# A change to a kernel

A Trainium2 kernel in raw Bass. Each change is traced through the code before it is run; then its result is given, and at the end why.

## The inputs

From the reference program:

~~~python
D_MODEL = 1024
BATCH = 1
SEQ = 512
DEPTH = 1
CHUNK = 64
Q_BLOCK = 128
HEAD_DIM = 64
N_HEADS_SB = 8
N_HEADS_FOX = 8
D_SB = N_HEADS_SB * HEAD_DIM
D_FOX = N_HEADS_FOX * HEAD_DIM
N_BRANCH = 2
IN_SIZES = (D_SB, D_SB, D_SB, D_SB,
            D_FOX, D_FOX, D_FOX, D_FOX,
            N_HEADS_FOX,
            N_BRANCH * D_MODEL)
D_IN = sum(IN_SIZES)
EPS = 1e-6
NEG_BIG = -1e30
QBLK = 128
MEM_LEN = 256
POOL_WIDTH = D_MODEL // 4
POOL_GROUPS = 4
POOL_GDIM = POOL_WIDTH // POOL_GROUPS
POOL_WINDOWS = (2, 4, 8, 16)
RWKV_WIDTH = D_MODEL // 4
RWKV_HEAD = 64
RWKV_HEADS = RWKV_WIDTH // RWKV_HEAD
D_DECAY_LORA = 64
D_AAA_LORA = 64
D_GATE_LORA = 128
RWKV_COLS = 3 * RWKV_WIDTH + D_DECAY_LORA + D_AAA_LORA + D_GATE_LORA
RWKV_SPLITS = tuple(int(i) for i in np.cumsum(
    [RWKV_WIDTH, RWKV_WIDTH, RWKV_WIDTH, D_DECAY_LORA, D_AAA_LORA]))
RWKV_GN_EPS = 64e-5
DIFF_WIDTH = D_MODEL // 2
DIFF_HEADS = 4
DIFF_VDIM = DIFF_WIDTH // DIFF_HEADS
XA_HEADS = 4
def setup_inputs(seed=0):
    out = dict(first_inputs(seed))
    for name, value in second_inputs(seed + 1).items():
        if name != "x":
            out[name + "_2"] = value
    return out
def setup_inputs(seed=0):
    import zlib
    import numpy as np
    out = dict(_drawn_inputs(seed))
    spreads = {}
    factors = {'norm_g': 5.339,
     'b_gate': 8.0,
     'mix_norm_g_2': 2.917,
     'pool_scale_2': 7.451,
     'rwkv_w2_2': 6.956,
     'rwkv_a0_2': 5.845,
     'rwkv_k_k_2': 6.152,
     'rwkv_k_a_2': 4.048,
     'rwkv_ln_w_2': 8.0,
     'rwkv_ln_b_2': 8.0,
     'diff_q_norm_2': 6.779,
     'diff_k_norm_2': 6.87,
     'diff_lk1_2': 4.647,
     'diff_lk2_2': 5.248,
     'diff_subln_2': 5.928,
     'xa_norm_g_2': 8.0,
     'mem_norm_g_2': 8.0,
     'xa_q_norm_2': 8.0,
     'xa_k_norm_2': 8.0,
     'ffn_norm_g_2': 12.575,
     'ffn_conv_b_2': 17.718}
    for name, (base, spread) in spreads.items():
        noise = np.random.default_rng([zlib.crc32(name.encode()), seed]).standard_normal(out[name].shape)
        drawn = base * np.exp(spread * noise) if base else spread * noise
        out[name] = __import__('jax').numpy.asarray(drawn.astype(out[name].dtype))
    for name, factor in factors.items():
        out[name] = (out[name] * factor).astype(out[name].dtype)
    return out
~~~

## The kernel

This version passes the check below. Parts that the changes do not touch are left out, as marked.

~~~python
from contextlib import ExitStack
import numpy as np
import concourse.bass as bass
from concourse import mybir
F32 = mybir.dt.float32
F32R = mybir.dt.float32r
BF16 = mybir.dt.bfloat16
ACT = mybir.ActivationFunctionType
ALU = mybir.AluOpType
P = 128
T = 512
D = 1024
KD = D // P
NB = T // P
HEAD = 64
HEADS = 8
FFN = 2816
KF = FFN // P
# ... lines 19 to 28 left out
CHUNK = 64
# ... lines 30 to 39 left out
HI = 2
# ... lines 41 to 48 left out
UP_PLAIN = 3
UP = 2 * (KF // 2 - UP_PLAIN)
STREAM = 63 + 2 * UP_PLAIN
DOWN_K = KF // 2
DOWN_N = T // 2
DOWN_PAIRS = KD // 2
DOWN_W = DOWN_K * P
A11, A12, A21, A22 = range(4)
S1, S2, S3, S4 = range(4)
FORMS = 7
P1, R5, P3, P6, R7, Q4, P2 = range(FORMS)
DOWN = FORMS * DOWN_PAIRS
DOWN_RAW, DOWN_HI = 5, 4
KH, TH = KD // 2, T // 2
UP_W = KH * P
UP_STEPS = [[(c, f) for c, fs in ((i, (P1, R5)), (i - 1, (Q4, P3)), (i, (R7, P6, P2))) if 0 <= c < UP for f in fs]
            for i in range(UP + 1)]
UP_STEPS[UP - 1] = [(c, f) for c, fs in ((UP - 1, (P1, R5, R7, P6)), (UP - 2, (Q4, P3)), (UP - 1, (P2,))) for f in fs]
UP_SEQ = [piece for step in UP_STEPS for piece in step]
UP_N = len(UP_SEQ)
UP_PAIRS = UP_N // 2
PAIR_RAW, PAIR_HI = 6, 4
# ... lines 71 to 76 stand in the diff
MADE = [key for m in range(2 * UP_PLAIN, KF) for key in [("gact", m)] + [("T1", k) for k in second_of_first(m)]] + \
    [(t, g) for t in ("T2", "T3", "T4") for g in range(4)]
GROUPS = ((0, 3), (3, 6), (6, 9), (9, 11))
PARAM_COLS = {}
_at = 0
for _n, _c in (("c", 8), ("b_ada", 24), ("norm_g", 8), ("b_gate", 16), ("final_g", 8), ("mix_g", 8),
               ("pool_scale", 2), ("mu", 8), ("w0", 2), ("a0", 2), ("k_k", 2), ("k_a", 2), ("r_k", 2),
               ("ln_w", 2), ("ln_b", 2), ("dq_g", 1), ("dk_g", 1), ("lq", 2), ("lk", 2), ("subln", 1),
               ("xa_g", 8), ("mem_g", 8), ("xq_g", 2), ("xk_g", 2), ("ffn_g", 8), ("conv_w", 66),
               ("conv_b", 22), ("b_forget", 1), ("lora", 256), ("g2", 256), ("pool_w", 256)):
# ... lines 87 to 140 left out
def build(nc, x_in, mem_in, params_in, consts_in, ada_in, stream_in, with_f_in, down_in, up_in, out, x2_kept, kx_kept, vx_kept, nF_kept, sums_kept, up_sums):
    with ExitStack() as ctx:
        sems = {}
        def sem(name):
            if name not in sems:
                sems[name] = ctx.enter_context(nc.semaphore(name))
            return sems[name]
        class Ring:
# ... lines 149 to 152 left out
            def use(self, banks):
                self.banks = banks
                self.turn = 0
# ... lines 156 to 166 left out
            def full(self, eng, key):
                eng.wait_ge(self.filled, self.ids[key][0] + 1)
                return bank[self.ids[key][1]]
            def out(self, key):
                return moved[self.ids[key][1]]
            def wait_out(self, eng, key):
                eng.wait_ge(moved[self.ids[key][1]], self.ids[key][2])
# ... lines 174 to 184 left out
            def full(self, eng, key):
                eng.wait_ge(self.filled, self.ids[key][0] + 1)
                return two_banks[self.ids[key][1]]
# ... lines 188 to 196 left out
        def sb_both(name, *dims):
            with nc.sbuf_tensor(name, [P, int(np.prod(dims))], F32) as plain:
# ... lines 199 to 206 left out
        xres = sb("xres", KD, T)
        h_raw, h_lo = sb_both("h", KD, T)
        h_high, h_hi = sb_both("h_high", KD, T)
        sums = sb("sums", 4, T)
        sq, acc, rms = sums[:, 0:2, :], sums[:, 2, :], sums[:, 3, :]
# ... lines 212 to 218 left out
        with nc.sbuf_tensor("arena", [P, ARENA], F32) as arena:
# ... lines 220 to 224 left out
        def at_r(name, a, *dims):
            n = int(np.prod(dims))
            assert a + n <= ARENA, (a, n)
            with ExitStack() as held:
                if a:
                    held.enter_context(nc.sbuf_tensor(name + "_below", [P, a], F32))
                part = held.enter_context(nc.sbuf_tensor(name, [P, n], F32R))
            return view(part[:, :], dims)
        def par(name, j=0, n=1):
            a = PARAM_COLS[name][0] + j
            return params[:, a:a + n]
# ... lines 236 to 246 left out
        def ones(n, rows=P):
# ... lines 248 to 255 left out
        qb, kb, vb = at(6144, 4, T), at(8192, 4, T), at(10240, 4, T)
# ... lines 257 to 318 left out
        first_raw, first_lo = at(KF * T, DOWN_K, DOWN_N), at_r("first_low", KF * T, DOWN_K, DOWN_N)
        SPARE = KF * T + 2 * quad
        second_lo = at_r("second_low", SPARE, DOWN_K, DOWN_N)
        t_hi = [at_r("t0_high", KF * T + quad, DOWN_K, DOWN_N), at_r("t1_high", SPARE + quad, DOWN_K, DOWN_N)]
# ... lines 323 to 325 left out
        q11, q12, q21, q22 = (quarter(gact_raw, i, n) for i in range(2) for n in range(2))
        l11, l12, l21, l22 = (quarter(gact_lo, i, n) for i in range(2) for n in range(2))
        form_raw = [q11, q11, q22, q11, q12, first_raw, q21]
        form_lo = [first_lo, second_lo, l22, l11, l12, first_lo, l21]
# ... lines 330 to 337 left out
        th_raw = [h11, ts_raw[0], h22, ts_raw[1], h12, ts_raw[2], h21]
        th_lo = [hl11, ts_lo[0], hl22, ts_lo[1], hl12, ts_lo[2], hl21]
        th_hi = [hh11, ts_hi[0], hh22, ts_hi[1], hh12, ts_hi[2], hh21]
        kept1, kept2, kept3 = ([sums[:, i, TH * p:TH * (p + 1)] for p in range(2)] for i in range(3))
        conv_in = at(SPARE + KH * TH * 6, 3, T + 2)
# ... lines 343 to 349 left out
        M = Ring("main", [0, 1, 2, 3])
# ... lines 351 to 362 left out
        chunk_end = []
# ... lines 364 to 395 left out
        UP_BANK = {P1: 0, P6: 0, R5: 1, P3: 1, R7: 2, Q4: 2, P2: 3}
        def up_bank_no(c, f):
            return 4 * (1 - c % 2) + UP_BANK[f]
        def up_bank(c, f):
            return bank[up_bank_no(c, f)][:, 0:TH]
        def up_tile(c, half):
# ... lines 402 to 410 stand in the diff
        def split_at(f, g):
            return g + 1 if f == 0 else DOWN_K + len(GROUPS) * (f - 1) + g + 1
        DOWN_SLOT = [1, 2, 0, 3, 4]
        DOWN_FREE = [104, 108, UP_N, UP_N, UP_N]
        DOWN_HI_SLOT = [1, 0, 2, 3]
        DOWN_HI_FREE = [108, UP_N, UP_N, UP_N]
        FROM_POOL = tuple(i for i in range(DOWN) if i % DOWN_PAIRS == 0)
# ... lines 418 to 425 left out
        def down_hi(i):
            s = DOWN_HI_SLOT[i % DOWN_HI]
            return slot_of(w_hi, s, DOWN_W) if s < HI else h_slots[2][s - HI][:, 0:DOWN_W]
# ... lines 429 to 458 left out
        def _(pe):
# ... lines 460 to 655 left out
            def side(i):
                tile, part = divmod(i, 2)
                key, m = ("vb", tile) if tile < 4 else ("zb", tile - 4) if tile < 8 else ("g", tile - 8)
# ... lines 659 to 797 left out
            def products(o, col, lhs, rhs, signal=None):
                for c in range(NB):
                    for hh, p in QUADS:
                        rows, tok = slice(HEAD * hh, HEAD * (hh + 1)), slice(P * c + CHUNK * p, P * c + CHUNK * (p + 1))
                        mm(o[hh][CHUNK * p:CHUNK * (p + 1), col + CHUNK * c:col + CHUNK * (c + 1)], lhs[rows, tok],
                           rhs[rows, tok], True, True, signal if (c, hh, p) == (NB - 1, 1, 0) else None)
            def squared(o, lhs, rhs, signal):
                for c in range(NB):
                    for hh, p in QUADS:
                        rows, col = slice(CHUNK * p, CHUNK * (p + 1)), 256 * hh + CHUNK * c
# ... lines 808 to 813 left out
            def crossed(o, col, parts, signal=None, first=lambda c: True, skip=False):
                for c in range(NB):
                    for n, (lhs, rhs) in enumerate(parts):
                        for hh, p in QUADS:
                            rows = slice(CHUNK * p, CHUNK * (p + 1))
# ... lines 819 to 821 left out
            def twisted(o, col, lhs, rhs, outward, signal=None):
                for c in range(NB):
                    for hh, p in ((0, 0), (0, 1), (1, 1 - outward), (1, outward)):
                        near, far = slice(CHUNK * p, CHUNK * (p + 1)), slice(CHUNK * (p ^ hh), CHUNK * ((p ^ hh) + 1))
                        rows, cols = (near, far) if outward else (far, near)
# ... lines 827 to 902 left out
            for c in range(1, NCH):
# ... lines 904 to 908 left out
                if c < NCH - 1:
                    o = C[1].take(pe, ("S", c))
                    for j in range(2):
                        for hh in range(2):
                            rows = slice(HEAD * hh, HEAD * (hh + 1))
# ... lines 914 to 917 left out
                for j in range(2):
                    for hh in range(2):
                        rows = slice(HEAD * hh, HEAD * (hh + 1))
# ... lines 921 to 928 left out
            def mixed_in(pair, first, last):
                if first == 0:
# ... lines 931 to 933 left out
                    pe.wait_ge(sem("weights_split"), PIECES * len(chunk_end))
                slot, hi, lo = mixed_banks[pair][0:3]
                for mi in range(2):
                    o, cols = mixed_banks[pair][3 + mi], slice(P * mi, P * (mi + 1))
                    for n in range(first, last):
                        k = MIX_ORDER[n]
                        if k in POOL_SPLITS:
                            pe.wait_ge(sem("heads_split"), POOL_SPLITS.index(k) + 1)
                        else:
                            pe.wait_ge(sem("mixers_split"), MIX_SPLITS.index(k) + 1)
# ... lines 944 to 1002 left out
                    project("xq", 1, KD, h, T, first=KD - 1)
                if i == 4:
                    head_sum(XA_HEADS - 1)
# ... lines 1006 to 1012 stand in the diff
                    for mi in range(2):
                        o = M.take(pe, ("up", 2 * j + mi, half))
                        for k in range(KD):
# ... lines 1016 to 1024 left out
                    chunk_end[-1] = ("up", 2 * j + 1, half)
            M.use([4, 5, 6, 7, 0, 1, 2, 3])
            for n, (c, f) in enumerate(UP_SEQ):
                if f == P6:
                    pe.wait_ge(sem("up_copied"), 2 * c + 1)
                elif f == Q4:
                    pe.wait_ge(sem("product_moved"), moved_at(c, SUM3))
                elif f == P3:
                    pe.wait_ge(sem("product_moved"), moved_at(c, C22))
                elif c < 2:
                    M.take(pe, ("up", c, f, "bank"))
                elif f == P1:
                    pe.wait_ge(sem("up_copied"), 2 * (c - 2) + 2)
                else:
                    pe.wait_ge(sem("product_moved"), moved_at(c - 2, {R5: C12, R7: C21, P2: C11}[f]))
                q = n // 2
                if q in PAIRS_POOL:
                    pe.wait_ge(sem("piece_low_pool"), 2 * PAIRS_POOL.index(q) + n % 2 + 1)
                elif n % 2 == 0:
                    pe.wait_ge(sem("piece_low"), PAIRS_DVE.index(q) + 1)
                if c == 0:
                    pe.wait_ge(sem("token_split"), T_ORDER.index(f) + 1)
                whi, wlo = (piece_of(v, n).rearrange("p (k n) -> p k n", k=KH) for v in (pair_hi, pair_lo))
                o = up_bank(c, f)
                for k in range(KH):
# ... lines 1050 to 1053 left out
                    mm(o, wlo[:, k, :], right[0], False, last, sem("product_done") if last else None, skip=True)
            for i in range(DOWN):
                f, p = down_form(i)
                if f in DOWN_BEFORE:
                    pe.wait_ge(sem("product_moved"), MOVED_UP + DOWN_PAIRS * DOWN_BEFORE[f] + p + 1)
                else:
                    pe.wait_ge(sem("product_moved"), moved_at(UP - 2 + f, C12))
                o = down_bank(i)
                whi, wlo = (v(i).rearrange("p (k n) -> p k n", k=DOWN_K) for v in (down_hi, down_lo))
                for k in range(DOWN_K):
# ... lines 1064 to 1066 left out
                    elif i in FROM_POOL and k % 3 == 0:
                        pe.wait_ge(sem("piece_low_pool"), 2 * len(PAIRS_POOL) + len(GROUPS) * FROM_POOL.index(i) + g + 1)
                    if p == 0 and f == 0:
                        pe.wait_ge(sem("forms_split"), split_at(f, k))
                    elif p == 0 and k % 3 == 0:
                        pe.wait_ge(sem("forms_split"), split_at(f, g))
# ... lines 1073 to 1076 left out
                    mm(o, wlo[:, k, :], right[0], False, last, sem("product_done") if last else None, skip=True)
            assert len(chunk_end) == STREAM
        @block.scalar
        def _(act):
            links = [0]
            def link(ins):
                links[0] += 1
                ins.then_inc(sem("act_link"), 1)
                act.wait_ge(sem("act_link"), links[0])
            chunks = [0]
            def full(key):
                return (F if key in F.ids else M).full(act, key)
# ... lines 1089 to 1113 left out
                    act.wait_ge(sem("product_done"), 2 * (q - PAIR_HI) + 2)
# ... lines 1115 to 1117 left out
                act.wait_ge(sem("product_done"), DOWN_HI_FREE[i] if i < DOWN_HI else UP_N + i - DOWN_HI + 1)
# ... lines 1119 to 1177 left out
            def first_high(first, last):
                for k in range(first, last):
                    act.wait_ge(sem("h_raw"), k + 1)
# ... lines 1181 to 1232 left out
            def silu(tag, m):
# ... lines 1234 to 1239 left out
                link(nc.scalar.activation(e, gated[tag][:, m, :], ACT.Exp, scale=-1.0))
# ... lines 1241 to 1253 left out
            for m in range(4):
                move(("qa", m), qa[:, m, :], scale=HEAD ** -0.5)
                split_after(m)
            for _ in range(2):
# ... lines 1258 to 1263 stand in the diff
            act.wait_ge(sem("keys_kept"), 32)
            for m in range(4):
                silu("a", m)
            for m in range(4):
# ... lines 1268 to 1273 left out
                .then_inc(M.out("f"), 1)
            M.wait_out(act, "f")
            link(nc.scalar.activation(fa, fx, ACT.Abs))
            link(nc.scalar.activation(fa, fa, ACT.Exp, scale=-1.0))
# ... lines 1278 to 1283 stand in the diff
                    c, half = divmod(m, 2)
                    move(("vb", m), vb[:, 2 * half:2 * half + 2, 256 * c:256 * (c + 1)],
                         lambda o: o.rearrange("p (b n) -> p b n", b=2), F)
                else:
                    move(("zb", m - 4), gated["b"][:, m - 4, :], None, F)
            def stick_step(i):
                if i % 2 == 0 and 2 <= i <= N:
                    side_out(i // 2 - 1)
                if i < N:
# ... lines 1293 to 1297 left out
                    link(nc.scalar.activation(e, o[:, :, 0:end], ACT.Abs))
                    link(nc.scalar.activation(e, e, ACT.Exp, scale=-1.0))
# ... lines 1300 to 1358 left out
            for i in range(2 * N + LAG):
                if i < N + 2:
                    stick_step(i)
                if i == N + 1:
                    act.wait_ge(sem("silu"), 8)
                    act.dma_start(nF_bc[1], nF_kept[2:4, :].partition_broadcast(P)).then_inc(sem("nF1_loaded"), 16)
                if i >= N:
# ... lines 1366 to 1371 stand in the diff
            for _ in range(2):
                split_weights()
            for m in range(KD):
                act.wait_ge(sem("merged_raw"), m + 1)
# ... lines 1376 to 1378 left out
            def between_blocks(k):
                act.wait_ge(sem("h_raw"), KD + k + 1)
                high(h_hi[:, k, :], h_raw[:, k, :], sem("h_hi"))
                split_after(k)
            squares(2, xres, T, lambda k: M.wait_out(act, ("wo", k)), between_blocks)
            act.dma_start(at(MIX_AT, DIFF_COL - MIX_COL), consts_in[:, MIX_COL:DIFF_COL]).then_inc(sem("mix_loaded"), 16)
# ... lines 1385 to 1390 stand in the diff
                for key, dst, bias, power in (("rw", decay[j], npar("w0", j), con("neg_half")),
                                              ("ra", avec[j], npar("a0", j), 0.0)):
                    o = M.full(act, (key, j))
                    nc.scalar.activation(dst, o, ACT.Exp, scale=-1.0, bias=bias).then_inc(M.out((key, j)), 1)
# ... lines 1395 to 1464 left out
            for i, nat in enumerate((vnat, knat, bnat, anat)):
                move(("nat", 0, i), nat[0], four)
            dq_inverse(7)
            for i, nat in enumerate((vnat, knat, bnat, anat)):
                move(("nat", 1, i), nat[1], four)
# ... lines 1470 to 1475 stand in the diff
            def dv_out(first, last):
                for i in range(first, last):
                    c, b = divmod(i, NB)
# ... lines 1479 to 1554 left out
            act.dma_start(xres, x2_kept).then_inc(sem("x2_back"), 16)
# ... lines 1556 to 1577 left out
            def before_queries(k):
                act.wait_ge(sem("h_raw"), 2 * KD + k + 1)
                high(h_hi[:, k, :], h_raw[:, k, :], sem("h_hi"))
                if k != 1:
                    split_after(k)
            squares(4, xres, T, lambda k: M.wait_out(act, ("wo2", k)), before_queries)
# ... lines 1584 to 1627 left out
            def before_ffn(k):
                act.wait_ge(sem("h_raw"), 3 * KD + k + 1)
                high(hf_hi[k], hf_raw[:, k, :], sem("h_hi"))
                split_after(k)
            squares(5, xres, T, lambda k: M.wait_out(act, ("xo", k)), before_ffn)
            inverse_rms(5, T)
            nc.scalar.preload_act_table_set("gelu_and_others")
            def gelu(m):
                act.wait_ge(sem("conv"), m + 1)
                nc.scalar.activation(gact_raw[:, m, :], gact_raw[:, m, :], ACT.Gelu).then_inc(sem("gelu"), 1)
            def first_high_of(m):
                if m < DOWN_K:
                    if m < 2 * UP_PLAIN:
                        M.wait_out(act, ("up", m, 1))
                    else:
# ... lines 1643 to 1649 stand in the diff
                act.wait_ge(sem("product_done"), up_at(c, f))
                if c >= 2:
                    act.wait_ge(sem("product_moved"), moved_at(c - 2, C11 if f == P1 else C12))
                to = kept1 if f == P1 else kept2
# ... lines 1654 to 1676 stand in the diff
                for c, f in step:
                    if n and UP_SEQ[n - 1][1] in (P1, P6):
                        keep(*UP_SEQ[n - 1])
                    if n % 2 == 0:
# ... lines 1681 to 1683 left out
                    if i == 0:
                        if f == P2:
                            for m in range(4, 6):
                                first_high_of(m)
                    elif i % 2 == 1:
                        if f == (R7 if i < UP - 1 else P2):
                            tap(up_tile(i - 1, 0))
                        if f == (P6 if i < UP - 1 else P2):
                            tap(up_tile(i - 1, 1))
                    else:
                        if f == (P1 if i < UP else Q4):
                            gelu(up_tile(i - 2, 0))
# ... lines 1696 to 1704 left out
            def form_high(f):
                act.wait_ge(sem("product_done"), UP_N + DOWN_PAIRS * (f - 1))
                for g, (first, last) in enumerate(GROUPS):
                    act.wait_ge(sem("forms_made"), {R5: made_at("T1", DOWN_K - 1), P6: made_at("T2", g), R7: made_at("T3", g),
                                                    Q4: made_at("T4", g)}.get(f, made_at("gact", KF - 1)))
                    high(t_hi[f % 2][:, first:last, :], form_raw[f][:, first:last, :], sem("forms_hi"))
# ... lines 1711 to 1718 left out
        def _(dve):
            links = [0]
            tt, ts, stt = nc.vector.tensor_tensor, nc.vector.tensor_scalar, nc.vector.scalar_tensor_tensor
            def link(ins):
                links[0] += 1
                ins.then_inc(sem("dve_link"), 1)
                dve.wait_ge(sem("dve_link"), links[0])
# ... lines 1726 to 1736 left out
            def low(lo, raw, hi, done):
                return tt(lo, raw, hi.bitcast(F32), ALU.subtract).then_inc(done, 1)
# ... lines 1739 to 1743 left out
            def low_h(n, k, lo, raw, hi):
                dve.wait_ge(sem("h_hi"), KD * n + k + 1)
                low(lo[:, k, :], raw[:, k, :], hi[:, k, :], sem("h_ready"))
            dve.wait_ge(sem("params_loaded"), 16)
            ts(nparams[:, :], params[:, 0:NCOLS], -1.0, None, ALU.mult).then_inc(sem("negated"), 1)
            tt(small[:, 0:2], par("lq", 0, 2), par("lk", 0, 2), ALU.mult).then_inc(sem("lam_products"), 1)
# ... lines 1750 to 1752 left out
            for k in range(KD):
                dve.wait_ge(sem("memory_hi"), k + 1)
                stt(memn_lo[:, k, :], mem_raw[:, k, :], par("mem_g", k), memn_hi[:, k, :].bitcast(F32),
                    ALU.mult, ALU.subtract).then_inc(sem("memory_ready"), 1)
            for k in range(KD):
                add_square(0, k, MEM)
            def keys_out(first, last):
                for m in range(first, last):
                    o = M.full(dve, ("kx", m))
                    tt(kx0[:, m, :], o[:, 0:MEM], rms[:, 0:MEM], ALU.mult).then_inc(M.out(("kx", m)), 1)
# ... lines 1763 to 1797 left out
                        .then_inc(sem("h_raw"), 1)
# ... lines 1799 to 1928 left out
                    ts(h_raw[:, m, :], xres[:, m, :], gmix[:, m:m + 1], None, ALU.mult).then_inc(sem("h_raw"), 1)
# ... lines 1930 to 1986 left out
            for j in range(2):
# ... lines 1988 to 1997 left out
                for part in range(2):
                    rows = slice(64 * part, 64 * part + 64)
# ... lines 2000 to 2124 left out
            for j in range(2):
                o = MEANS.full(dve, ("ymean", j))
                tt(tA[j], tA[j], o, ALU.subtract).then_inc(MEANS.out(("ymean", j)), 1)
# ... lines 2128 to 2135 left out
            for n, k in enumerate(MIX_SPLITS):
                dve.wait_ge(sem("mixers_hi"), len(POOL_SPLITS) + n + 1)
                low(mix_lo[k], ycat03[:, k, :] if k < 4 else mix_raw[k - 4], mix_hi[k], sem("mixers_split"))
            dve.wait_ge(sem("x2_back"), 16)
            def queries_input(m):
                if m < KD:
                    M.wait_out(dve, ("wo2", m))
                    ts(h_raw[:, m, :], xres[:, m, :], par("xa_g", m), None, ALU.mult).then_inc(sem("h_raw"), 1)
# ... lines 2144 to 2156 left out
            def query_out(m):
# ... lines 2158 to 2160 left out
                tt(qx[:, m, :], o, rms[:, :], ALU.mult).then_inc(M.out(("xq", m)), 1)
# ... lines 2162 to 2167 left out
            def memory_weights(n):
                if 0 <= n < N:
# ... lines 2170 to 2172 left out
                    ts(w, w, small[:, 14 + n % 3:15 + n % 3], None, ALU.mult).then_inc(sem("xa_w"), 1)
            def memory_step(i):
# ... lines 2175 to 2185 left out
                for n in (i - 5, i - 6):
                    if 0 <= n < N and n % NB == NB - 1:
                        m = 2 * (n // NB) + i - 5 - n
                        dve.wait_ge(sem("xa_hi"), m + 1)
                        low(ox_lo[m // 4][:, m % 4, :], ox_raw[m // 4][:, m % 4, :], ox_hi[:, m, :], sem("xa_split"))
# ... lines 2191 to 2201 left out
            def ffn_input(m):
                if m < KD:
                    M.wait_out(dve, ("xo", m))
                    ts(hf_raw[:, m, :], xres[:, m, :], par("ffn_g", m), None, ALU.mult).then_inc(sem("h_raw"), 1)
                if m >= 1:
                    dve.wait_ge(sem("h_hi"), 3 * KD + m)
                    low(hf_lo[:, m - 1, :], hf_raw[:, m - 1, :], hf_hi[m - 1], sem("h_ready"))
# ... lines 2209 to 2225 stand in the diff
                dve.wait_ge(sem("gelu"), m + 1)
                link(tt(gact_raw[:, m, :], gact_raw[:, m, :], rms[:, :], ALU.mult))
                o = M.full(dve, ("up", m, 1))
                tt(gact_raw[:, m, :], o, gact_raw[:, m, :], ALU.mult).then_inc(M.out(("up", m, 1)), 1)
            def first_form(m):
                if m < DOWN_K:
                    dve.wait_ge(sem("forms_hi"), m + 1)
                    low(form_lo[0][:, m, :], q11[:, m, :], t_hi[0][:, m, :], sem("forms_split"))
                for k in second_of_first(m):
                    dve.wait_ge(sem("forms_split"), split_at(0, k))
                    tt(q11[:, k, :], q11[:, k, :], q12[:, k, :], ALU.subtract).then_inc(sem("forms_made"), 1)
            def low_pair(q):
                if q in PAIRS_DVE:
                    dve.wait_ge(sem("piece_hi"), q + 1)
                    low(pair_lo(q), pair_raw(q), pair_hi(q), sem("piece_low"))
            def to_tile(c, half, side):
                cols = slice(TH * side, TH * (side + 1))
                m = up_tile(c, half)
                return other[:, half, cols] if c % 2 else conv_in[:, m % 3, 2:T + 2][:, cols]
            def down_low(i):
# ... lines 2246 to 2268 stand in the diff
                    dve.wait_ge(sem("gelu"), m + 1)
                    if half == 0:
                        dve.wait_ge(sem("product_moved"), moved_at(c, C12))
# ... lines 2272 to 2281 stand in the diff
            dve.wait_ge(sem("token_made"), KD + 2)
            stt(ts_raw[1], h22, -1.0, ts_raw[0], ALU.mult, ALU.subtract).then_inc(sem("token_made"), 1)
            dve.wait_ge(sem("token_made"), KD + 3)
            tt(ts_raw[2], h21, ts_raw[1], ALU.add).then_inc(sem("token_made"), 1)
# ... lines 2286 to 2305 stand in the diff
            n = 0
            for i, step in enumerate(UP_STEPS):
                for c, f in step:
                    if n:
# ... lines 2310 to 2326 stand in the diff
            up_out(UP_N - 1)
            down_low(1)
            gact_out(UP - 1)
            def tile_of(p, half, first=0, last=T):
                return xres[:, 2 * p + half, first:last]
            def to_output(v, o, op):
                return tt(v, v, o, op)
            def down_out(i):
                f, p = down_form(i)
                dve.wait_ge(sem("product_done"), UP_N + i + 1)
                if f:
                    dve.wait_ge(sem("product_moved"), MOVED_UP + i - DOWN_PAIRS + 1)
# ... lines 2339 to 2343 left out
                if f == P6:
                    to_output(c12, o, ALU.add)
                    both = tile_of(p, 1).rearrange("q (a n) -> q a n", a=2)
                    ins = to_output(both, o.unsqueeze(1).broadcast_to([P, 2, DOWN_N]), ALU.subtract)
                else:
                    c, op = {P1: (c11, ALU.add), R5: (c22, ALU.subtract), P3: (c12, ALU.add), R7: (c22, ALU.add),
                             Q4: (c21, ALU.add), P2: (c11, ALU.add)}[f]
                    ins = to_output(c, o, op)
                ins.then_inc(sem("product_moved"), 1)
            for i in range(DOWN):
                f, g = down_form(i + DOWN_PAIRS)
                if i:
                    down_out(i - 1)
# ... lines 2357 to 2380 stand in the diff
            def low_weights(first, last):
                for c in range(first, last):
                    n = width_of(c) // PIECES
                    for i in range(PIECES):
                        cols = slice(n * i, n * (i + 1))
                        pool.wait_ge(sem("weights_hi"), PIECES * c + i + 1)
                        nc.gpsimd.tensor_tensor(lo_of(c)[:, cols], raw_of(c)[:, cols], hi_of(c)[:, cols].bitcast(F32),
# ... lines 2388 to 2397 stand in the diff
                    pool.dma_start(sums_kept[to, p], down_in[what, p], accum_op=ALU.add, max_dma_last_dim=4 * DOWN_W)\
                        .then_inc(sem("sums_added"), 16)
            def add_up(to, what, copied):
                pool.wait_ge(sem("sums_copied"), 16 * copied)
                for p in range(DOWN_PAIRS):
# ... lines 2403 to 2435 stand in the diff
            for j in range(2):
# ... lines 2437 to 2443 stand in the diff
                for j in range(2):
                    if lv == 1:
                        pool.wait_ge(sem(f"A_moved{j}"), 1)
# ... lines 2447 to 2449 left out
            for n, k in enumerate(POOL_SPLITS):
                if n == len(POOL_SPLITS) - 1:
                    low_weights(core, core + 1)
                pool.wait_ge(sem("mixers_hi"), n + 1)
# ... lines 2454 to 2460 stand in the diff
            ins.then_inc(sem("conv_zero"), 1)
            low_weights(up + HI, STREAM)
            for q in PAIRS_POOL:
                pool.wait_ge(sem("piece_hi"), q + 1)
                for n in (2 * q, 2 * q + 1):
                    nc.gpsimd.tensor_tensor(piece_of(pair_lo, n), piece_of(pair_raw, n), piece_of(pair_hi, n).bitcast(F32),
                                            ALU.subtract).then_inc(sem("piece_low_pool"), 1)
            for i in FROM_POOL:
                pool.wait_ge(sem("piece_hi"), UP_PAIRS + i + 1)
                for first, last in GROUPS:
                    cols = slice(P * first, P * last)
                    nc.gpsimd.tensor_tensor(down_lo(i)[:, cols], down_raw(i)[:, cols], down_hi(i)[:, cols].bitcast(F32),
                                            ALU.subtract).then_inc(sem("piece_low_pool"), 1)
        @block.sync
        def _(sp):
# ... lines 2476 to 2501 left out
            sp.dma_start(xres[:, :, :], x_in).then_inc(sem("x_loaded"), 16)
# ... lines 2503 to 2528 left out
            sp.wait_ge(sem("sums_added"), 8 * 16 * DOWN_PAIRS)
            for n, (c, f) in enumerate(UP_SEQ):
                q = n // 2
                if n % 2 == 0:
# ... lines 2533 to 2535 left out
                    else:
                        sp.wait_ge(sem("product_done"), 2 * (q - PAIR_RAW) + 2)
                sp.dma_start(piece_of(pair_raw, n), up_from[f][c]).then_inc(pair_loaded(q)[0], 16)
            down_from = [down_in[A11], sums_kept[S1], sums_kept[S4], sums_kept[S2], sums_kept[S3], down_in[A22], down_in[A12]]
            for i in range(DOWN):
                f, p = down_form(i)
                sp.wait_ge(sem("product_done"), DOWN_FREE[i] if i < DOWN_RAW else UP_N + i - DOWN_RAW + 1)
# ... lines 2543 to 2546 left out
                    sp.wait_ge(sem("product_moved"), MOVED_UP + DOWN_PAIRS * f + p + 1)
# ... lines 2548 to 2583 left out
def lay_stream(a):
    w_in, w_in2, up = (np.asarray(a[k])[0] for k in ("w_in", "w_in_2", "ffn_w_up_2"))
# ... lines 2586 to 2609 left out
def kernel(**inputs):
# ... lines 2611 to 2613 left out
    rows = lambda v: np.ascontiguousarray(v.T.reshape(KD, P, -1).transpose(1, 0, 2))
# ... lines 2615 to 2626 left out
    ins = [nc.dram_tensor("in_" + n, list(v.shape), F32, kind="ExternalInput").ap() for n, v in arrays.items()]
# ... lines 2628 to 2632 left out
    sums_kept = nc.dram_tensor("sums_kept", [4, DOWN_PAIRS, P, DOWN_W], F32, kind="Internal").ap()
    up_sums = nc.dram_tensor("up_sums", [4, UP, P, UP_W], F32, kind="Internal").ap()
# ... lines 2635 to 2638 left out
~~~

## The check

Each version is built for the chip and then run in the instruction-level simulator with its race detector on. The run must end, and the outputs must be finite and agree with the reference within bounds. A version can fail by a data race, a semaphore race, a deadlock, NaN or inf, wrong values, a read of memory that it has not written, or a refusal by the build. The simulator fills memory that was never written with NaN and refuses most reads of bytes that still belong to an earlier tile.

## Change 1, to the kernel above

~~~diff
--- before.py
+++ after.py
@@ -71,6 +71,7 @@
 PAIRS_POOL = [q for q in range(UP_PAIRS) if q % 7 in (2, 5)]
 PAIRS_DVE = [q for q in range(UP_PAIRS) if q % 7 not in (2, 5)]
 UP_MOVES = 5
+FIRST_AT = {2: (0, 1), 3: (2, 3), 4: (4, 5), 5: (6, 7), 6: (8, 9), 7: (10,)}
 T_ORDER = (P1, R5, R7, P6, P2, Q4, P3)
 def second_of_first(m):
     return range(2 * (m - DOWN_K), min(2 * (m - DOWN_K) + 2, DOWN_K)) if m >= DOWN_K else range(0)
@@ -402,9 +403,9 @@
             return 2 * (UP_PLAIN + c // 2) + half
         def up_at(c, f):
             return UP_SEQ.index((c, f)) + 1
-        C11, SUM3, C22, C21, C12 = range(1, UP_MOVES + 1)
+        C11, SUM3, C22, C21, C12 = range(UP_MOVES)
         def moved_at(c, which):
-            return UP_MOVES * c + which
+            return UP_MOVES * c + ((SUM3, C22, C11, C21, C12) if c == UP - 1 else range(UP_MOVES)).index(which) + 1
         MOVED_UP = UP_MOVES * UP
         def made_at(*key):
             return MADE.index(key) + 1
@@ -1006,7 +1007,7 @@
             project("xo", KD, KD, lambda k: (ox_hi[:, k, :], ox_lo[k // 4][:, k % 4, :]), T,
                     lambda k: pe.wait_ge(sem("xa_split"), k + 1))
             hf = lambda k: (hf_hi[k], hf_lo[:, k, :])
-            M.use([0, 1, 2, 3, 4, 5])
+            M.use([4, 5, 0, 1, 2, 3])
             for j in range(UP_PLAIN):
                 for half in range(2):
                     slot, w = next_chunk(KD, 256)
@@ -1258,6 +1259,8 @@
                 split_weights()
             act.wait_ge(sem("kx_ready"), 8)
             act.dma_start(kx_kept, kx0).then_inc(sem("keys_kept"), 16)
+            for to in (S1, S3):
+                act.dma_start(sums_kept[to], down_in[A21]).then_inc(sem("sums_copied"), 16)
             rows_out("va", va)
             o = TR.full(act, "gate")
             nc.scalar.activation(gate_rows, o, ACT.Copy).then_inc(TR.out("gate"), 1)
@@ -1278,6 +1281,8 @@
             nc.scalar.activation(fa, fa, ACT.Ln, bias=1.0).then_inc(sem("f_ln"), 1)
             for _ in range(2):
                 split_weights()
+            act.wait_ge(sem("sums_added"), 2 * 16 * DOWN_PAIRS)
+            act.dma_start(sums_kept[S2], sums_kept[S1]).then_inc(sem("sums_copied"), 16)
             N = PAIRS * NB
             def side_out(m):
                 if m < 4:
@@ -1366,6 +1371,10 @@
                     fox_step(i - N)
             for m in range(4):
                 gated_high(4 + m)
+            act.wait_ge(sem("sums_added"), 3 * 16 * DOWN_PAIRS)
+            act.dma_start(sums_kept[S4], sums_kept[S2]).then_inc(sem("sums_copied"), 16)
+            for to in (S1, S3):
+                act.dma_start(up_sums[to], up_in[A21]).then_inc(sem("sums_copied"), 16)
             for m in range(SIDE_G, 16):
                 gate_out(m)
                 gate_inverse(m)
@@ -1385,6 +1394,8 @@
             inverse_rms(2, T)
             squares(3, xres, T, lambda k: act.wait_ge(sem("x2_ready"), k + 1))
             act.dma_start(x2_kept, xres).then_inc(sem("x2_stored"), 16)
+            act.wait_ge(sem("sums_added"), 6 * 16 * DOWN_PAIRS)
+            act.dma_start(up_sums[S2], up_sums[S1]).then_inc(sem("sums_copied"), 16)
             split_weights()
             inverse_rms(3, T, rms2)
             def lora_rates(j):
@@ -1470,6 +1481,8 @@
             M.wait_out(act, ("bonus", 1))
             act.dma_start(dist, consts_in[:, DIFF_COL:].rearrange("p (a b) -> p a b", a=DIFF_HEADS))\
                 .then_inc(sem("dist_loaded"), 16)
+            act.wait_ge(sem("sums_added"), 7 * 16 * DOWN_PAIRS)
+            act.dma_start(up_sums[S4], up_sums[S2]).then_inc(sem("sums_copied"), 16)
             split_weights()
             PV.wait_out(act, "zcols")
             act.wait_ge(sem("decayed"), 8)
@@ -1643,7 +1656,10 @@
                         act.wait_ge(sem("forms_made"), made_at("gact", m))
                     high(t_hi[0][:, m, :], q11[:, m, :], sem("forms_hi"))
             def tap(m):
-                act.wait_ge(sem("product_moved"), moved_at(m - 2 * UP_PLAIN - m % 2, C12))
+                if m < 2 * UP_PLAIN:
+                    M.wait_out(act, ("up", m, 0))
+                else:
+                    act.wait_ge(sem("product_moved"), moved_at(m - 2 * UP_PLAIN - m % 2, C12))
                 nc.scalar.activation(gact_raw[:, m, :], conv_in[:, m % 3, 0:T], ACT.Identity, scale=par("conv_w", m),
                                      bias=par("conv_b", m)).then_inc(sem("taps"), 1)
             def keep(c, f):
@@ -1654,23 +1670,28 @@
                 nc.scalar.activation(to[c % 2], up_bank(c, f), ACT.Copy).then_inc(sem("up_copied"), 1)
             split_weights()
             for m in range(2):
+                tap(m)
+            for m in range(2):
                 gelu(m)
             split_weights()
             for i, f in enumerate(T_ORDER):
+                if i == 4:
+                    for m in range(2, 4):
+                        tap(m)
                 act.wait_ge(sem("token_made"), KD + 4)
                 high(th_hi[f], th_raw[f], sem("token_hi"))
             split_weights()
-            for m in range(2):
-                first_high_of(m)
             for m in range(2, 4):
                 gelu(m)
             split_weights()
-            for m in range(2, 4):
+            for m in range(4):
                 first_high_of(m)
             for m in range(4, 6):
-                gelu(m)
+                tap(m)
             pair_high(0)
             pair_high(1)
+            for m in range(4, 6):
+                gelu(m)
             pair_high(2)
             n = 0
             for i, step in enumerate(UP_STEPS):
@@ -2209,17 +2230,14 @@
             residual("xo", 5, ffn_input)
             dve.wait_ge(sem("conv_zero"), 1)
             dve.wait_ge(sem("rms_ready"), 6)
-            def conv(m, plain):
+            def to_conv(m):
+                if m >= 3:
+                    dve.wait_ge(sem("conv"), m - 2)
+                o = M.full(dve, ("up", m, 0))
+                tt(conv_in[:, m % 3, 2:T + 2], o, rms[:, :], ALU.mult).then_inc(M.out(("up", m, 0)), 1)
+            def conv(m):
                 a, c = conv_in[:, m % 3, :], gact_raw[:, m, :]
-                if plain:
-                    if m >= 3:
-                        dve.wait_ge(sem("conv"), m - 2)
-                    o = M.full(dve, ("up", m, 0))
-                    tt(a[:, 2:T + 2], o, rms[:, :], ALU.mult).then_inc(M.out(("up", m, 0)), 1)
-                    M.wait_out(dve, ("up", m, 0))
-                    link(ts(c, a[:, 0:T], par("conv_w", m), par("conv_b", m), ALU.mult, ALU.add))
-                else:
-                    dve.wait_ge(sem("taps"), m - 2 * UP_PLAIN + 1)
+                dve.wait_ge(sem("taps"), m + 1)
                 link(stt(c, a[:, 1:T + 1], par("conv_w", KF + m), c, ALU.mult, ALU.add))
                 stt(c, a[:, 2:T + 2], par("conv_w", 2 * KF + m), c, ALU.mult, ALU.add).then_inc(sem("conv"), 1)
             def gact_plain(m):
@@ -2246,23 +2264,29 @@
                 if i < DOWN and i not in FROM_POOL:
                     dve.wait_ge(sem("piece_hi"), UP_PAIRS + i + 1)
                     low(down_lo(i), down_raw(i), down_hi(i), sem("piece_low"))
+            def second_outputs(c):
+                k2, k3 = kept2[c % 2], kept3[c % 2]
+                dve.wait_ge(sem("up_copied"), 2 * c + 2)
+                tt(k3, up_bank(c, R7), k2, ALU.subtract).then_inc(sem("product_moved"), 1)
+                dve.wait_ge(sem("product_moved"), moved_at(c, SUM3))
+                tt(to_tile(c, 1, 1), k3, up_bank(c, R5), ALU.subtract).then_inc(sem("product_moved"), 1)
             def up_out(n):
                 c, f = UP_SEQ[n]
                 if f not in (P2, Q4, P3):
                     return
                 dve.wait_ge(sem("product_done"), n + 1)
                 moved_ = lambda ins: ins.then_inc(sem("product_moved"), 1)
-                k1, k2, k3 = kept1[c % 2], kept2[c % 2], kept3[c % 2]
+                k1, k2 = kept1[c % 2], kept2[c % 2]
                 if f == P2:
                     moved_(tt(to_tile(c, 0, 0), up_bank(c, P2), k1, ALU.add))
-                    dve.wait_ge(sem("up_copied"), 2 * c + 2)
-                    moved_(tt(k3, up_bank(c, R7), k2, ALU.subtract))
-                    dve.wait_ge(sem("product_moved"), moved_at(c, SUM3))
-                    moved_(tt(to_tile(c, 1, 1), k3, up_bank(c, R5), ALU.subtract))
+                    if c < UP - 1:
+                        second_outputs(c)
                 elif f == Q4:
                     moved_(tt(to_tile(c, 1, 0), up_bank(c, Q4), k2, ALU.subtract))
                 else:
                     moved_(tt(to_tile(c, 0, 1), up_bank(c, P3), k2, ALU.add))
+                    if c == UP - 2:
+                        second_outputs(UP - 1)
             def gact_out(c):
                 for half in range(2):
                     m = up_tile(c, half)
@@ -2272,10 +2296,21 @@
                     tt(gact_raw[:, m, :], gact_raw[:, m, :], other[:, half, :], ALU.mult).then_inc(sem("forms_made"), 1)
                     if m >= DOWN_K:
                         first_form(m)
-            for m in range(2):
-                conv(m, True)
-            for k in range(KD):
-                stt(h_raw[:, k, :], xres[:, k, :], par("ffn_g", k), rms[:, :], ALU.mult, ALU.mult).then_inc(sem("token_made"), 1)
+            def normed(first, last):
+                for k in range(first, last):
+                    stt(h_raw[:, k, :], xres[:, k, :], par("ffn_g", k), rms[:, :], ALU.mult, ALU.mult)\
+                        .then_inc(sem("token_made"), 1)
+            def low_tokens(i):
+                f = T_ORDER[i]
+                dve.wait_ge(sem("token_hi"), i + 1)
+                low(th_lo[f], th_raw[f], th_hi[f], sem("token_split"))
+            to_conv(0)
+            normed(0, 1)
+            conv(0)
+            to_conv(1)
+            normed(1, 2)
+            conv(1)
+            normed(2, KD)
             dve.wait_ge(sem("token_made"), KD)
             tt(ts_raw[0], h11, h12, ALU.subtract).then_inc(sem("token_made"), 1)
             tt(h12, h12, h22, ALU.subtract).then_inc(sem("token_made"), 1)
@@ -2286,20 +2321,23 @@
             for m in range(2):
                 gact_plain(m)
             for m in range(2, 4):
-                conv(m, True)
-            for i, f in enumerate(T_ORDER):
-                dve.wait_ge(sem("token_hi"), i + 1)
-                low(th_lo[f], th_raw[f], th_hi[f], sem("token_split"))
+                to_conv(m)
+            for i in range(3):
+                low_tokens(i)
+            for m in range(2, 4):
+                conv(m)
+            for i in range(3, 5):
+                low_tokens(i)
             for m in range(2, 4):
                 gact_plain(m)
-            for m in range(2):
-                first_form(m)
             for m in range(4, 6):
-                conv(m, True)
-            for m in range(2, 4):
-                first_form(m)
+                to_conv(m)
             low_pair(0)
+            for m in range(4, 6):
+                conv(m)
             low_pair(1)
+            for i in range(5, FORMS):
+                low_tokens(i)
             for m in range(4, 6):
                 gact_plain(m)
             low_pair(2)
@@ -2310,17 +2348,15 @@
                         up_out(n - 1)
                     if n % 2 == 1:
                         low_pair((n + 5) // 2)
+                    if f == R5:
+                        for m in FIRST_AT.get(i, ()):
+                            first_form(m)
                     if i % 2 == 1:
-                        if f == R5:
-                            for m in range(2):
-                                m = 2 * UP_PLAIN - 2 + m if i == 1 else up_tile(i - 3, m)
-                                if m < DOWN_K:
-                                    first_form(m)
                         if f == (P6 if i < UP - 1 else P2):
-                            conv(up_tile(i - 1, 0), False)
+                            conv(up_tile(i - 1, 0))
                     elif i:
                         if f == (R5 if i < UP else Q4):
-                            conv(up_tile(i - 2, 1), False)
+                            conv(up_tile(i - 2, 1))
                         if f == P6:
                             gact_out(i - 1)
                     n += 1
@@ -2357,24 +2393,30 @@
                 if i == 0:
                     down_low(2)
                 down_low(i + 3)
-                if f < FORMS:
-                    first, last = GROUPS[g]
-                    rows = lambda v: v[:, first:last, :]
+                rows = lambda v, g: v[:, GROUPS[g][0]:GROUPS[g][1], :]
+                def form_low(f, g):
+                    dve.wait_ge(sem("forms_hi"), split_at(f, g))
+                    low(rows(form_lo[f], g), rows(form_raw[f], g), rows(t_hi[f % 2], g), sem("forms_split"))
+                if f == R5 and g < 2:
+                    form_low(f, 2 * g)
+                    form_low(f, 2 * g + 1)
+                elif f == R5:
+                    dve.wait_ge(sem("forms_made"), made_at("T1", DOWN_K - 1))
+                    for part in (2 * g - 4, 2 * g - 3):
+                        stt(rows(q11, part), rows(q22, part), -1.0, rows(q11, part), ALU.mult, ALU.subtract)\
+                            .then_inc(sem("forms_made"), 1)
+                elif f < FORMS:
                     if f == P3:
                         dve.wait_ge(sem("forms_made"), made_at("T2", 3))
-                        tt(rows(q12), rows(q12), rows(q22), ALU.subtract).then_inc(sem("forms_made"), 1)
+                        tt(rows(q12, g), rows(q12, g), rows(q22, g), ALU.subtract).then_inc(sem("forms_made"), 1)
                     if f == P6:
                         dve.wait_ge(sem("product_done"), UP_N + DOWN_PAIRS)
-                        tt(rows(first_raw), rows(q21), rows(q11), ALU.add).then_inc(sem("forms_made"), 1)
+                        tt(rows(first_raw, g), rows(q21, g), rows(q11, g), ALU.add).then_inc(sem("forms_made"), 1)
                     if f == Q4:
                         dve.wait_ge(sem("forms_made"), made_at("T4", g))
                     if f == R7:
                         dve.wait_ge(sem("forms_made"), made_at("T3", g))
-                    dve.wait_ge(sem("forms_hi"), split_at(f, g))
-                    low(rows(form_lo[f]), rows(form_raw[f]), rows(t_hi[f % 2]), sem("forms_split"))
-                    if f == R5:
-                        dve.wait_ge(sem("forms_made"), made_at("T1", DOWN_K - 1))
-                        stt(rows(q11), rows(q22), -1.0, rows(q11), ALU.mult, ALU.subtract).then_inc(sem("forms_made"), 1)
+                    form_low(f, g)
             down_out(DOWN - 1)
         @block.gpsimd
         def _(pool):
@@ -2388,10 +2430,6 @@
                                                 ALU.subtract).then_inc(sem("weights_split"), 1)
             nc.gpsimd.memset(small[:, 63:64], 0.0).then_inc(sem("fills"), 1)
             mixers = chunk_end.index(("zr", 1))
-            def copy(to, what, added=0):
-                if added:
-                    pool.wait_ge(sem("sums_added"), 16 * DOWN_PAIRS * added)
-                pool.dma_start(to, what).then_inc(sem("sums_copied"), 16)
             def add_down(to, what, copied):
                 pool.wait_ge(sem("sums_copied"), 16 * copied)
                 for p in range(DOWN_PAIRS):
@@ -2403,33 +2441,20 @@
                     chunks = slice(UP // 4 * p, UP // 4 * (p + 1))
                     pool.dma_start(up_sums[to, chunks], up_in[what, chunks], accum_op=ALU.add, max_dma_last_dim=8192)\
                         .then_inc(sem("sums_added"), 16)
-            low_weights(0, 12)
-            copy(sums_kept[S1], down_in[A21])
-            copy(sums_kept[S3], down_in[A21])
-            low_weights(12, 15)
+            vb, go = chunk_end.index(("vb", 1)), chunk_end.index(("oa", 3)) + 3
+            low_weights(0, vb - 4)
             add_down(S1, A22, 2)
+            low_weights(vb - 4, vb - 2)
             add_down(S3, A11, 2)
-            low_weights(15, 18)
-            copy(sums_kept[S2], sums_kept[S1], 2)
-            copy(up_sums[S1], up_in[A21])
-            low_weights(18, 20)
-            copy(up_sums[S3], up_in[A21])
-            low_weights(20, 22)
-            add_down(S2, A11, 5)
-            add_up(S1, A22, 5)
-            low_weights(22, 24)
-            add_up(S3, A11, 5)
-            low_weights(24, 26)
-            copy(sums_kept[S4], sums_kept[S2], 5)
-            copy(up_sums[S2], up_sums[S1], 5)
-            low_weights(26, 28)
-            add_down(S4, A12, 7)
-            add_up(S2, A11, 7)
-            low_weights(28, 33)
-            copy(up_sums[S4], up_sums[S2], 7)
-            low_weights(33, 36)
-            add_up(S4, A12, 8)
-            low_weights(36, mixers + HI)
+            low_weights(vb - 2, vb + 3)
+            add_down(S2, A11, 3)
+            low_weights(vb + 3, go + 2)
+            add_down(S4, A12, 6)
+            low_weights(go + 2, go + 3)
+            add_up(S1, A22, 6)
+            low_weights(go + 3, go + 4)
+            add_up(S3, A11, 6)
+            low_weights(go + 4, mixers + HI)
             pool.wait_ge(sem("x2_ready"), 1)
             for s in range(3):
                 nc.gpsimd.memset(zraw[:, s, 0:1], 0.0)
@@ -2437,7 +2462,9 @@
                 ins = nc.gpsimd.memset(pool_u[:, j, 0:PAD], 0.0)
             ins.then_inc(sem("pads_zero"), 1)
             core = chunk_end.index(("dq", 7)) + 4
-            low_weights(mixers + HI, core)
+            low_weights(mixers + HI, core - 6)
+            add_up(S2, A11, 7)
+            low_weights(core - 6, core)
             pool.wait_ge(sem("mix_loaded"), 16)
             lower = con("lower", 5, CHUNK)
             for lv in range(1, 6):
@@ -2454,7 +2481,9 @@
                 nc.gpsimd.tensor_tensor(mix_lo[k], ycat03[:, k, :] if k < 4 else mix_raw[k - 4], mix_hi[k].bitcast(F32),
                                         ALU.subtract).then_inc(sem("heads_split"), 1)
             up = chunk_end.index(("up", 1, 0))
-            low_weights(core + 1, up + HI)
+            low_weights(core + 1, core + 4)
+            add_up(S4, A12, 8)
+            low_weights(core + 4, up + HI)
             pool.wait_ge(sem("h_raw"), 3 * KD + 1)
             for s in range(3):
                 ins = nc.gpsimd.memset(conv_in[:, s, 0:2], 0.0)
~~~

### Trace

1. The diff in order.
 - `FIRST_AT`: steps for `first_form(0..10)`.
 - `moved_at`: new `product_moved` order for c = UP-1.
 - `M.use([4, 5, 0, 1, 2, 3])`: PSUM banks of the plain up tiles.
 - Act: eight DRAM copies into `sums_kept`/`up_sums`, on `sums_copied`, all but the first two gated by `sums_added`.
 - Act: `tap(m)` for m < 6, writing `gact_raw`, incrementing `taps`; taps, gelus, splits and `first_high_of` reordered.
 - DVE: `conv` split into `to_conv` and `conv`; `second_outputs`; `normed`; `low_tokens`; `FIRST_AT` used.
 - DVE: the R5 down forms regrouped.
 - Pool: `copy` removed, adds moved among `low_weights`.

2. `moved_at`. UP = 2*(11-3) = 16. For c = 0 the ranks are C11=1, SUM3=2, C22=3, C21=4, C12=5, the old values. For c = 7 they are 36 to 40. For c = 15 the list is SUM3=76, C22=77, C11=78, C21=79, C12=80. DVE issue order: step 15 is P1, R5, R7, P6 of 15, then Q4, P3 of 14, then P2 of 15. P2(14) moved 71, 72, 73; Q4(14) gives 74, P3(14) gives 75, then `second_outputs(15)` gives 76 and 77, P2(15) gives 78, Q4(15) 79, P3(15) 80. The numbers agree, and `MOVED_UP` stays 80.

3. Are R5(15) and R7(15) finished when `second_outputs(15)` reads them? It follows `product_done` for P3(14), which stands after both in PE order. It waits `up_copied` >= 32, the P6 keep of c = 15, which act issues before its Q4(14) item. That keep waits for 13's C12 = 70, already moved. No cycle forms. PE meanwhile writes bank 3 (P2); bank 2 is rewritten by Q4(15) after 76, bank 1 by P3(15) after 77. `to_tile(15,1,1)` writes `other`, last read by `gact_out(13)` in step 14. `kept3[1]` was last read at c = 13. No collision.

4. Banks. Takes go (0,0),(1,0) to 4,5; (0,1),(1,1) to 0,1; (2,0),(3,0) to 2,3; (2,1),(3,1) to 4,5; (4,0),(5,0) to 0,1; (4,1),(5,1) to 2,3. The second `M.use` gives 4,5,6,7 for c = 0 (P1, R5, R7, P2) and 0..3 for c = 1, matching `up_bank_no`. `M.take` handles earlier occupants; its body is left out, but banks 4 and 5 were already members of this ring use.

5. Taps. `tap(m)` waits `M.wait_out(act, ("up", m, 0))`, the increment on `to_conv(m)`. The `conv_in[..., 0:2]` halo is covered because DVE waited `conv_zero` before that. `conv(m)` waits `taps` >= m+1; act taps run 0,1,2,3,4,5, then 6 in step 1, so the count matches the tile. Slot reuse: `to_conv(3)` waits `conv` >= 1, and conv(0) itself followed tap(0). In the loop tile 6 goes to slot 0 after conv(3), behind the wait of `gact_plain(3)` for `gelu` >= 4, which act reaches only after its wait for `conv` >= 4. `gact_raw` is written by act after DVE's whole prefix. The halves of `conv` are linked. Every pairing has its wait.

6. Can act and DVE block each other? STREAM = 69, so the four splits here are chunks 65 to 68, and (0,0),(0,1) are chunks 63, 64. Act: split 65, tap 0,1, gelu 0,1, split 66, token highs 0..3, tap 2,3 (needs chunk 65), highs 4..6, split 67, gelu 2,3, split 68, `first_high_of(0..3)`, tap 4,5 (chunk 67). DVE: to_conv/conv 0,1, tokens, `gact_plain(0,1)` (chunk 64), to_conv 2,3, lows 0..2 (highs 1..3, before act's taps 2,3), conv 2,3, lows 3,4, `gact_plain(2,3)` (chunk 66), to_conv 4,5, `low_pair(0)`, conv 4,5. Pair highs 0 and 1 precede gelu 4,5 on act and `low_pair(0)`, `low_pair(1)` precede `gact_plain(4,5)` on DVE. Each wait points backwards.

7. Does `normed(0,1)` overwrite a live input? It writes `h_raw[0]` after up(0,0) rather than after up(1,0). The old writes already came before up(0,1) and later `hf` products had to finish, so `hf` is not stored there.

8. `FIRST_AT`. Each step 2..7 contains one R5. `first_form` runs 0,1 | 2,3 | 4,5 | 6,7 | 8,9 | 10, so `forms_hi` m+1 and `forms_split` stay in tile order. T1 rows 0,1 are made by `first_form(11)` in `gact_out(5)`, step 6 at P6, after 0..9 were split at that step's R5. But `first_form(11)` uses only `second_of_first`: it waits `forms_split` >= 1 and 2, satisfied. Tile 10 at step 7 is where it stood before. T1 order in `MADE` is unchanged.

9. R5 down forms. For i = 0, lows of groups 0,1 wait `forms_hi` 12, 13; i = 1 groups 2,3 wait 14, 15. `form_high(R5)` handles all groups in one call after `product_done` UP_N. Act's lines calling it are left out; `down_low(2..4)` precede the second pair of lows, so down products 0..3 need nothing later from DVE. `second_lo` begins at SPARE, over the token sums; `forms_hi` past 11 implies all up products ended. T2 parts 0,1 at i = 2 and 2,3 at i = 3 overwrite q11 after all four highs and lows of R5. P3's in-place low of q22 starts at i = 4 after `made_at("T2", 3)`. `form_low` for R7 and Q4 keeps its `forms_made` waits.

10. Sums. DOWN_PAIRS = 4, so each add gives 64. Act copies S1, S3 (32); pool adds S1, S3 (128); act waits 128, copies S2 (48); pool waits 48, adds (192); act waits 192, copies S4, up S1, up S3 (96); pool waits 96, adds three (384); act waits 384, copies up S2 (112); pool adds (448); act waits 448, copies up S4 (128); pool waits 128, adds (512), which is sync's wait 8*64. At every wait the threshold is the total outstanding, so mixed completion from several DMAs cannot satisfy it early. All sources are the ones used before. Plain fp32 copies on the act queue are legal, with row runs far below 65,535 descriptors.

11. Could act's new waits stall while pool waits `weights_hi`? For 128, pool needs chunks below vb-2; act stands after f and two more splits. For 192 it needs chunks below vb+3, after the vb/zb sides. For 384 it needs oa3+6, after the wo outputs exist. For 448 it needs below dq7-2, whereas pool's later masks already require core. Split positions are partly left out; nothing printed shows a shortage.

12. The riskiest new access is `second_outputs(15)`, closed by `product_done` of P3(14), `up_copied` 32 and PE's waits at 76 and 77. The remaining risk is a deadlock between act's `sums_added` waits and pool's `weights_hi`, whose chunk positions are not fully printed. The forecast is a pass.

Verdict before the run: it passes the check (chance of passing: 82 in 100).

### Result

The version passed the check. It also gave the right result on a Trainium2 chip.

## Why change 1 passed

A near version failed with a semaphore race:

~~~text
SemaphoreRace: Pool (I-13763) waits for semaphore $200 sums_copied >= 64, which can be met by Activation (I-9869) (incremented it to 64) and also by Activation (I-9871) (incremented it to 96): on hardware the wait may pass after either.
~~~

From that version to this one (the hunks that bear on the fault; 2 others are left out):

~~~diff
--- before.py
+++ after.py
@@ -2443,11 +2449,11 @@
             low_weights(vb - 2, vb + 3)
             add_down(S2, A11, 3)
-            low_weights(vb + 3, go)
-            add_down(S4, A12, 4)
-            low_weights(go, go + 2)
+            low_weights(vb + 3, go + 2)
+            add_down(S4, A12, 6)
+            low_weights(go + 2, go + 3)
             add_up(S1, A22, 6)
-            low_weights(go + 2, go + 3)
+            low_weights(go + 3, go + 4)
             add_up(S3, A11, 6)
-            low_weights(go + 3, mixers + HI)
+            low_weights(go + 4, mixers + HI)
             pool.wait_ge(sem("x2_ready"), 1)
             for s in range(3):
~~~

The fragile place is the shared count `sums_copied`. Each Activation copy adds 16: S1 and S3 make 32, S2 makes 48. After `sums_added` reaches 192, three copies are issued with no wait between them: S4, then `up_sums[S1]` and `up_sums[S3]`, ending at 96.

The near version had `add_down(S4, A12, 4)`, a wait for 64. The message names that pair: Activation's increments to 64 and to 96 can both meet it. The value 64 means only that 16 of the 48 increments of these three copies have arrived, from whichever of them. The DMA page of the Trainium skill says completion is not FIFO per issuing engine and that DMAs sharing a semaphore can fill each other's count. Pool could then accumulate into `sums_kept[S4]` before or during its copy. The harm on a chip is likely, not run.

Here `add_down(S4, A12, 6)` waits for 96, everything issued up to then. Activation cannot add more early: its next copy stands behind `sums_added` at 6 * 64 = 384, which needs the S4, up S1 and up S3 adds. The other waits, 32, 48, 112 and 128, also equal the total issued. After 32, 48 and 112 the next copy stands behind `sums_added` at 128, 192 and 448, and after 128 no copy follows. The deciding rule is behind the message: when DMA copies share one semaphore, an increment that a wait does not count must be ordered after the wait or after the increments that it counts. The skill page gives its hardware reason.

The trace in hindsight. The forecast was right. Step 10 decided it, recounting 32, 48, 96, 112, 128 against 128, 192, 384, 448, 512 and finding each wait equal to the total outstanding. Step 5 is false in "`gact_raw` is written by act after DVE's whole prefix": `tap(m)` for m below 6 waits only for `to_conv(m)`; `conv(m)` is ordered by `taps` >= m+1. Step 4 rested on the left-out body of `M.take`, step 7 on the unprinted place of `hf_raw`, step 9 on the left-out calls of `form_high`, step 11 on left-out split positions. The descriptor remark in step 10 was not counted. The passing simulator run settles the deadlock doubt of steps 11 and 12 for the simulator; the chip run gave the right result.

To carry over. When DMA copies move to another queue and share one semaphore with the waits for them, check that each copy that a wait does not count is ordered after the wait, as behind the waiter's own work, or after the completion of the copies that it counts.
